# A change to a kernel

A Trainium2 kernel in raw Bass. Each change is traced through the code before it is run; then its result is given, and at the end why.

## The inputs

From the reference program:

~~~python
D_MODEL = 1024
BATCH = 1
SEQ = 256
DEPTH = 1
N_META = 16
GRID_W = 64
Q_BLOCK = 128
HEAD_DIM = 64
ROPE_THETA = 10000.0
EPS = 1e-6
A_HEADS = 8
A_KV_HEADS = 2
A_GROUP = A_HEADS // A_KV_HEADS
A_WIDTH = A_HEADS * HEAD_DIM
A_KV_WIDTH = A_KV_HEADS * HEAD_DIM
B_HEADS = 4
B_VDIM = 2 * HEAD_DIM
B_WIDTH = B_HEADS * B_VDIM
MIX_WIDTH = A_WIDTH + B_WIDTH
IN_WIDTH = A_WIDTH + 2 * A_KV_WIDTH + 3 * B_WIDTH
D_FF = -(-8 * D_MODEL // (3 * 256)) * 256
GMLP_WIDTH = 512
GMLP_GROUPS = 4
GMLP_GROUP_DIM = GMLP_WIDTH // GMLP_GROUPS
CHUNK = 128
ATTN_PATTERNS = ((128, 1), (512, 4), (2048, 16))
N_ATTN_GROUPS = len(ATTN_PATTERNS)
HEADS_PER_GROUP = 4
HEAD_DIM_2 = 128
ATTN_GROUP_WIDTH = HEADS_PER_GROUP * HEAD_DIM_2
ATTN_WIDTH = N_ATTN_GROUPS * ATTN_GROUP_WIDTH
ROPE_DIM = HEAD_DIM_2 // 4
ROPE_THETA_2 = 500000.0
N_BRANCHES = 2
D_FF_2 = 4 * D_MODEL
D_IN = 2 * GMLP_WIDTH + 3 * ATTN_WIDTH + N_BRANCHES * D_MODEL
NORM_EPS = 1e-6
MASK_VALUE = -1e30
def setup_inputs(seed=0):
    out = dict(first_inputs(seed))
    for name, value in second_inputs(seed + 1).items():
        if name != "x":
            out[name + "_2"] = value
    return out
def setup_inputs(seed=0):
    import zlib
    import numpy as np
    out = dict(_drawn_inputs(seed))
    spreads = {}
    factors = {'a_q_norm_g': 6.855,
     'a_k_norm_g': 6.075,
     'b_lambda_k1': 8.0,
     'b_lambda_q2': 8.0,
     'b_gate_2': 8.0,
     'ln_v_bias_2': 6.886,
     'b_spatial_2': 2.885}
    for name, (base, spread) in spreads.items():
        noise = np.random.default_rng([zlib.crc32(name.encode()), seed]).standard_normal(out[name].shape)
        drawn = base * np.exp(spread * noise) if base else spread * noise
        out[name] = __import__('jax').numpy.asarray(drawn.astype(out[name].dtype))
    for name, factor in factors.items():
        out[name] = (out[name] * factor).astype(out[name].dtype)
    return out
~~~

## The kernel

This version passes the check below. Parts that the changes do not touch are left out, as marked.

~~~python
import math
from collections import namedtuple
from contextlib import ExitStack
import numpy as np
import concourse.bass as bass
from concourse import mybir
F32 = mybir.dt.float32
F32R = mybir.dt.float32r
ALU = mybir.AluOpType
ACT = mybir.ActivationFunctionType
AX = mybir.AxisListType.X
P = 128
# ... lines 13 to 25 left out
D_FF = -(-8 * D // (3 * 256)) * 256
# ... lines 27 to 34 left out
PAIRS1, PAIRS2 = D_FF // (2 * P), D_FF2 // (2 * P)
# ... lines 36 to 44 left out
    half = HD // 2
# ... lines 46 to 103 left out
class Weights:
    def __init__(self, a):
        self.fills, self.first, self.per, self.cols = [], {}, {}, {}
# ... lines 107 to 114 left out
        for h, name in enumerate(("oa", "ob")):
            self.slab((name, 0), a["w_out"][0][h * WIDE:(h + 1) * WIDE, :], 4, D)
        for f in range(2 * PAIRS1):
            self.first["up1", f] = len(self.fills)
            for w in range(2):
                self.fills.append([(lambda raw: raw, a["up1"][f, :, w, :])])
# ... lines 121 to 135 left out
        for f in range(2 * PAIRS2):
            self.first["up2", f] = len(self.fills)
            self.fills.append([(lambda raw: raw, a["up2"][f])])
        self.pairs = [a["down1"][i] for i in range(PAIRS1)] + [a["down2"][i] for i in range(PAIRS2)]
        self.slot, self.before, held = [], [], [None] * SLOTS
        up1, z, up2 = self.first["up1", 0], self.first["z", 1], self.first["up2", 0]
        for k in range(len(self.fills)):
            if k < up1:
                s = k % SLOTS
            elif k < z:
                s = up1 % SLOTS + k - up1 if k < up1 + 4 else (k - up1) % 4
            elif k < up2:
                s = (k - z) % SLOTS
            else:
                s = (up2 - z) % SLOTS + k - up2 if k < up2 + 4 else (k - up2) % 4
# ... lines 151 to 154 left out
        for k, pieces in enumerate(self.fills):
# ... lines 156 to 166 left out
        self.first[name], self.per[name] = len(self.fills), per
# ... lines 168 to 175 left out
        return (S.w_cut_pool if k in self.by_pool else S.w_cut), self.n_cut[k]
# ... lines 177 to 182 left out
w_landed0 w_landed1 w_landed2 w_landed3 w_rounded w_cut w_cut_pool w_used bank_done
# ... lines 184 to 189 left out
meta_copied meta_summed vb0_done vb1_done va_done
heads_turned heads_rounded heads_cut
scored maxed exped weighed_b gathered turned copied attended meta_weighed squared_b mean_b root_b scaled_b normed_a
# ... lines 193 to 199 stand in the diff
merged_a merged_b scale_squared scale_shrunk post_squared post_mean post_root post_scaled x_posted
vector_step pool_step
""".split()
# ... lines 203 to 206 left out
        T = Names()
        sems = {name: ctx.enter_context(nc.semaphore(name)) for name in SEMAPHORES}
        S = Semaphores(w_landed=[sems[f"w_landed{r}"] for r in range(RAW_SLOTS)],
                       x_landed=[sems[f"x_landed{t}"] for t in range(TILES)],
                       turned_landed=[sems[f"turned_landed{n}"] for n in range(KC // 2)],
                       post_landed=[sems[f"post_landed{t}"] for t in range(TILES)],
                       stored=[sems[f"stored{t}"] for t in range(TILES)],
                       pair_landed=[sems[f"pair_landed{n}"] for n in range(2)],
# ... lines 215 to 217 left out
        W = Weights(a)
# ... lines 219 to 223 left out
def allocate(nc, ctx, T):
    def sb(name, shape, dt=F32, c=ctx):
        return c.enter_context(nc.sbuf_tensor(name, shape, dt))
    T.psum = ctx.enter_context(nc.psum_tensor("psum", [P, 8, WIDE], F32))
    T.bank = [T.psum[:, n, :] for n in range(8)]
    T.w_raw = sb("w_raw", [P, RAW_SLOTS, SLOT])
    T.w_hi = sb("w_hi", [P, SLOTS, SLOT], F32R)
    T.w_lo = sb("w_lo", [P, SLOTS, SLOT], F32R)
    T.x = sb("x", [P, TILES, D])
    T.tmp = sb("tmp", [P, TILES, D])
    T.gains = sb("gains", [P, 4, KC])
    T.stat = sb("stat", [P, 32])
    T.half_neg = sb("minus_half", [P, 2 * 8])
    T.row_scale = sb("row_scale", [P, 4, TILES])
    T.small = sb("small", [P, SMALL])
    T.ident = T.small[:, 0:P]
    T.subln = T.small[:, P:P + 1]
    T.h_hi = sb("h_hi", [P, KC, SEQ], F32R)
    T.h_lo = sb("h_lo", [P, KC, SEQ], F32R)
    one = ExitStack()
    T.xm = sb("xm", [META, D], c=one)
    T.rope1m = sb("rope1m", [META, 4, HD], c=one)
    T.vectors = sb("vectors", [P, VECTORS], c=one)
    T.rope1 = T.vectors[:, 0:TILES * 4 * HD].rearrange("p (t k d) -> p t k d", t=TILES, k=4)
    T.hg = T.vectors[:, TILES * 4 * HD:(TILES + 1) * 4 * HD].rearrange("p (n d) -> p n d", n=4)
    T.lamv = T.vectors[:, (TILES + 1) * 4 * HD:VECTORS].rearrange("p (n d) -> p n d", n=4)
    T.meta_stack = sb("meta_stack", [P, KC, 32 + META], F32R, c=one)
    T.squares = sb("squares", [P, 2, WIDE], c=one)
    T.r_meta = sb("row_scale_meta", [META, 1], c=one)
    T.lamp = sb("lam_products", [P, 2, HD], c=one)
    T.lam = sb("lam", [P, 4], c=one)
    T.rg = sb("rope_gain", [P, TILES, 4, 2, HD], c=one)
    T.rgm = sb("rope_gain_meta", [META, 4, 2, HD], c=one)
    T.part = sb("rope_part", [P, 2, WIDE], c=one)
    T.head_ss = sb("head_square_sums", [P, 6, 2 * 8], c=one)
    T.low, T.kbm_raw = T.xm[:, 0:WIDE], T.xm[:, WIDE:D]
    T.kvm_raw = sb("kv_meta_raw", [META, 2 * KVW], c=one)
    T.qn, T.kb = T.tmp[:, :, 0:WIDE], T.tmp[:, :, WIDE:D]
    T.kbm = sb("kb_meta", [META, WIDE], c=one)
    T.vb = sb("vb", [P, TILES, WIDE], c=one)
    T.vbm = sb("vb_meta", [META, WIDE], c=one)
    T.partm = T.vbm
    T.ka1 = sb("ka_once", [P, TILES, KVW], c=one)
    T.ka = sb("ka", [P, TILES, 2 * KVW], c=one)
    T.kam1 = sb("ka_meta_once", [META, KVW], c=one)
    T.kam = sb("ka_meta", [META, 2 * KVW], c=one)
    T.va = sb("va", [P, TILES, KVW], c=one)
    T.qT = {c: sb(f"q{c}T", [P, 4, SEQ], F32R, c=one) for c in "ab"}
    T.qT_lo = {c: sb(f"q{c}T_lo", [P, 4, SEQ], F32R, c=one) for c in "ab"}
    T.kT = {c: sb(f"k{c}T", [P, n, KEYS], F32R, c=one) for c, n in (("a", 2), ("b", 4))}
    T.kT_lo = {c: sb(f"k{c}T_lo", [P, n, KEYS], F32R, c=one) for c, n in (("a", 2), ("b", 4))}
    T.maps = sb("maps1", [P, TILES, 8, KEYS], c=one)
    T.xt = T.maps[:, 0]
    T.meta_t = T.maps[:, 1, 0, 0:KC * META].rearrange("p (c n) -> p c n", c=KC)
    T.den = sb("den1", [P, 2, TILES, 8], c=one)
    T.nmax = sb("nmax1", [P, 2, TILES, 8], c=one)
    T.rden = sb("rden1", [P, TILES, 8], c=one)
    T.ratio = sb("b_ratio", [P, TILES, B_HEADS], c=one)
    T.pT = sb("maps_turned", [P, 2, 2, SEQ], c=one)
    T.meta_maps = T.squares[:, 1, 0:TILES * P].rearrange("p (t n) -> p t n", t=TILES)
    T.pTm = {"a": T.squares[:, 0, 0:SEQ], "b": T.squares[0:B_HEADS * META, 0, 0:SEQ]}
    T.vmD = {"a": sb("v_meta_blocks_a", [P, WIDE], c=one), "b": sb("v_meta_blocks_b", [B_HEADS * META, WIDE], c=one)}
    T.b_den = sb("b_den", [P, TILES, B_HEADS], c=one)
    T.b_ss = sb("b_square_sums", [P, TILES, B_HEADS], c=one)
    one.close()
    T.bg = [sb(f"b_gate{h}", [P, D]) for h in range(2)]
    T.ln = sb("ln_v", [P, 2, GMLP])
    T.mask = sb("mask", [P, 2 * SEQ + 2 * P])
    T.rope2 = sb("rope2", [P, TILES, 2, ROPE2])
    T.wspT = sb("w_spatial_T", [P, TILES, TILES, GROUPS, P])
    T.bsp = sb("b_spatial", [P, TILES, GROUPS])
    ffn = ExitStack()
    T.rows = sb("up_rows", [P, 2, WIDE], c=ffn)
    T.spread = sb("spread", [P, SEQ], c=ffn)
    T.hbuf = sb("hidden", [P, 2, 8, P], c=ffn)
    T.hid_hi = sb("hidden_hi", [P, 2, 7, P], F32R, c=ffn)
    T.hid_lo = sb("hidden_lo", [P, 2, 7, P], F32R, c=ffn)
    sb("apart", [P, SEQ], c=ffn)
    T.pair_raw = [sb("pair_raw", [P, 3, WIDE], c=ffn)[:], T.tmp[:].rearrange("p t (h n) -> p (t h) n", h=2)[:, 0:3, :]]
    T.pair_t = sb("pair_sums", [P, 2, 2, WIDE], c=ffn)
    T.form = {1: [T.tmp[:, n // 2, n % 2 * WIDE:(n % 2 + 1) * WIDE] for n in range(4)] + [T.pair_t[:, 1, 0, :]],
              2: [T.pair_raw[0][:, n, :] for n in range(3)] + [T.pair_t[:, 0, n, :] for n in range(2)]}
    T.pair_hi = [T.w_hi[:, 4:8, :].rearrange("p s n -> p (s n)")[:, 0:7 * WIDE].rearrange("p (m n) -> p m n", n=WIDE),
                 sb("pair_hi", [P, 7, WIDE], F32R, c=ffn)]
    T.pair_lo = [T.w_lo[:, 4:8, :].rearrange("p s n -> p (s n)")[:, 0:7 * WIDE].rearrange("p (m n) -> p m n", n=WIDE),
                 sb("pair_lo", [P, 7, WIDE], F32R, c=ffn)]
    T.last = {(0, 0): T.form[2][2], (0, 1): T.form[2][3], (1, 0): T.form[2][0], (1, 1): T.form[2][4]}
    ffn.close()
    T.ffn_rows = sb("ffn_rows", [P, TILES, WIDE])
# ... lines 313 to 329 left out
CUT = {"mixa": 0, "mixb": 2, "h2": 4, "h3": 8, "ya": 12, "yb": 14, "merged": 16, "h4": 20}
NORM = {"h2": 0, "h3": 4, "h4": 8}
# ... lines 332 to 337 left out
CONST_DMAS = 9
# ... lines 339 to 345 left out
PASSES = {name: ((0, 0, 4), (1, 0, 5)) for name in ("qb", "kb", "vb")}
PASSES["oa"] = ((0, 0, 3), (1, 0, 6), (0, 1, 3), (1, 1, 6))
PASSES["ob"] = ((0, 0, 0), (1, 0, 1), (0, 1, 2), (1, 1, 3))
# ... lines 349 to 358 stand in the diff
def pairs_summed(q):
    return q - (q > LAST1)
def pairs_used(q):
    return q - (q >= LAST1) - (q > LAST1)
def pair_loads(q):
    return 16 * sum(pair_place(p)[1] == pair_place(q)[1] for p in range(q + 1))
def pair_adds(q):
    return 16 * sum(pair_place(p)[1] == pair_place(q)[1] for p in range(q + 1) if p not in (LAST1, LAST2))
def pair_place(q):
    i = q if q <= LAST1 else q - FIRST2
# ... lines 369 to 380 left out
def sync_program(nc, a, out, T, S, W):
# ... lines 382 to 384 left out
    for k, pieces in enumerate(W.fills):
# ... lines 386 to 407 left out
def tensor_program(nc, T, S, W):
# ... lines 409 to 412 left out
    def chunk(x_hi, x_lo, k, c, per, kc, outs, width, first, last):
        w_hi, w_lo = w(T.w_hi, k, c, per), w(T.w_lo, k, c, per)
        for t in range(TILES):
            for n, (x, y) in enumerate(((x_hi, w_hi), (x_hi, w_lo), (x_lo, w_hi))):
                for h, b in enumerate(outs[t]):
# ... lines 418 to 420 left out
    def slab(name, chunks, outs, x_hi=T.h_hi, x_lo=T.h_lo, ready=None, meta=None, between=None):
        per = W.per[name]
        width = min(SLOT // per, WIDE)
        for j in range(chunks // per):
# ... lines 425 to 433 left out
            if meta is not None:
                if j == 0:
                    pe.wait_ge(S.meta_stacked, 1)
                for c in range(per):
                    kc = j * per + c
                    for n, half in enumerate((T.w_hi, T.w_lo)):
                        mm = pe.matmul(bank[meta][0:32 + META, 0:width], T.meta_stack[:, kc, :], w(half, k, c, per),
                                       start=kc == 0 and n == 0, stop=kc == chunks - 1 and n == 1)
            mm.then_inc(S.w_used, 1)
            if between is not None and (j, per - 1) in between:
                between[j, per - 1]()
    def first_chunk(kc):
# ... lines 446 to 458 left out
        if c == 1:
            mm.then_inc(S.w_used, 1)
# ... lines 461 to 466 left out
    def slab_by_bank(name, chunks, banks, x_hi=T.h_hi, x_lo=T.h_lo, ready=None, free=None):
        per, k0 = W.per[name], W.first[name]
        for n_bank, (t, h, b) in enumerate(banks):
            if free is not None:
                pe.wait_ge(*free[n_bank])
            for n_c in range(chunks):
# ... lines 473 to 480 left out
                if n_bank == len(banks) - 1 and c == per - 1:
                    mm.then_inc(S.w_used, 1)
            if n_bank < len(banks) - 1:
                mm.then_inc(S.bank_done, 1)
    def piece(name, n_pass, j):
# ... lines 486 to 502 left out
        if n_pass == (1 if name == "qb" else 2):
            mm.then_inc(S.w_used, 1)
        elif j == 3:
            mm.then_inc(S.bank_done, 1)
    def out_piece(name, n_pass, j):
        k, (t, h, b) = W.first[name, 0] + j, PASSES[name][n_pass]
        if j == 0 and (name == "oa" and n_pass > 1 or name == "ob" and b == SUMS["a"][0]):
            pe.wait_ge(S.x_added, n_pass - 1 if name == "oa" else 3)
# ... lines 511 to 521 left out
        if n_pass == 3:
            mm.then_inc(S.w_used, 1)
        elif j == 3:
            mm.then_inc(S.bank_done, 1)
    def turn_pairs(src, pairs, banks, waits):
        for t in range(TILES):
            for sem, n in waits[t]:
                pe.wait_ge(sem, n)
            for p, b in zip(pairs, banks):
                for j in range(2):
                    c = 2 * p + j
                    tr = pe.transpose(bank[b][:, j * SEQ + t * P:j * SEQ + (t + 1) * P],
                                      src[:, t, c * P:(c + 1) * P], ident[:])
                if t == TILES - 1:
                    tr.then_inc(S.cut_turned, 1)
# ... lines 537 to 791 left out
    def up_chunk(k, kc, out, passes=(0, 1, 2), last_pass=2):
        cols = slice(kc * P, (kc + 1) * P)
        w_hi, w_lo = T.w_hi[:, W.slot[k], cols], T.w_lo[:, W.slot[k], cols]
        for n, (x, y) in enumerate(((w_hi, T.h_hi), (w_hi, T.h_lo), (w_lo, T.h_hi))):
# ... lines 796 to 798 left out
    def up_group(k, out):
# ... lines 800 to 802 left out
        mm.then_inc(S.w_used, 1)
    def up_first(name, ready, rounded, spread, right=None):
        k0 = W.first[name, 0]
        for s, two in ((0, 0), (1, 0), (0, 1), (1, 1), (2, 0), (2, 1), (3, 0), (3, 1)):
# ... lines 807 to 817 left out
            for c in range(2):
                for k in ks:
                    mm = up_chunk(k, 2 * s + c, bank[4 + k - k0][:, 0:SEQ], (1,), 1)
                    if 2 * s + c == KC - 1:
                        mm.then_inc(S.w_used, 1)
# ... lines 823 to 827 left out
    def down(q, products, first=False, last=False):
        buf, i = pair_place(q)
        pe.wait_ge(S.hidden_cut, q + 1)
        for n_product, p in enumerate(products):
            x, y, b = PRODUCT[p]
            pe.wait_ge(S.pair_cut, pair_parts(q) + NEEDS[p])
            x_hi, x_lo = T.hid_hi[:, i, x - 1, :], T.hid_lo[:, i, x - 1, :]
            y_hi, y_lo = T.pair_hi[buf][:, y, :], T.pair_lo[buf][:, y, :]
            for n, (u, v) in enumerate(((x_hi, y_hi), (x_hi, y_lo), (x_lo, y_hi))):
                mm = pe.matmul(bank[b][:], u, v, start=first and n == 0, stop=last and n == 2)
            if last:
                mm.then_inc(S.product_done, 1)
        if products == LATE:
            mm.then_inc(S.pair_used, 1)
    def down_quarters(block, some):
        q = (LAST1, LAST2)[block - 1]
        buf, i = pair_place(q)
        pe.wait_ge(S.hidden_cut, q + 1)
        pe.wait_ge(S.pair_cut, pair_parts(q) + 2)
        for t, half, b in some:
            if b == 7:
                pe.wait_ge(S.up_taken, 2 * PAIRS1 if block == 1 else 2 * PAIRS1 + PAIRS2)
            for c in range(2):
# ... lines 851 to 853 left out
                for n, (u, v) in enumerate(((x_hi, y_hi), (x_hi, y_lo), (x_lo, y_hi))):
                    mm = pe.matmul(bank[b][:], u, v, start=b == 7 and c == 0 and n == 0, stop=c == 1 and n == 2)
            mm.then_inc(S.quarter_done, 1)
    up_first("up1", CUT["h2"], NORM["h2"], True, turn_x_right)
    up_two(W.first["up1", 2], 3)
    pe.wait_ge(S.up_taken, 2)
    up_two(W.first["up1", 3], 7)
    up_two(W.first["up1", 4], 6)
    for i in range(2, PAIRS1):
        if i == 2:
            pe.wait_ge(S.spread_copied, 1)
        else:
            pe.wait_ge(S.up_taken, 2 * i)
            up_two(W.first["up1", 2 * i], 7)
        down(i - 2, EARLY, first=i == 2)
        pe.wait_ge(S.up_taken, 4 if i == 2 else 2 * i + 1)
        up_two(W.first["up1", 2 * i + 1], 7)
        if i == 2:
            pe.wait_ge(S.up_taken, 5)
        down(i - 2, LATE, first=i == 2)
# ... lines 874 to 880 stand in the diff
            pe.wait_ge(*((S.v_gelued, 2) if g == 0 else (S.rows2_copied, 4 * g)))
        elif kind == "k" and g == 0:
            pe.wait_ge(S.u_done, 2)
# ... lines 884 to 891 left out
    def product_piece(kind, g, j):
# ... lines 893 to 896 left out
        if kind == "o" or (kind, g) == ("z", 1):
            name = "merged" if kind == "o" else "h3"
            for passes in ((0, 1), (2,)):
                for c in range(2):
                    if passes == (0, 1):
                        pe.wait_ge(*((S.norm_rounded, NORM["h3"] + j + 1) if name == "h3" and c == 0 else
# ... lines 903 to 905 left out
                    for t in range(TILES):
                        kc, x = 2 * j + c, (T.h_hi, T.h_lo)
                        mm = by_chunk(kc, kc == KC - 1, w(T.w_hi, k, c, 2), w(T.w_lo, k, c, 2), *x, kc, t, bank[banks[t]][:],
                                      passes)
            mm.then_inc(S.w_used, 1)
            return
        for c in range(2):
            kc = 2 * j + c
            mm = chunk(T.h_hi, T.h_lo, k, c, 2, kc, ((banks[0],), (banks[1],)), WIDE, kc == 0, kc == KC - 1)
        mm.then_inc(S.w_used, 1)
    def spatial():
        pe.wait_ge(S.v_done, 2)
        pe.wait_ge(S.consts_landed, 16 * CONST_DMAS)
        pe.wait_ge(S.cut_done, CUT["h3"] + 4)
# ... lines 920 to 934 left out
    def raw_scores(n):
# ... lines 936 to 949 left out
        for t in range(TILES):
            for i, (x_, y) in enumerate(((T.q2T, T.q2T), (T.q2T, T.q2T_lo), (T.q2T_lo, T.q2T))):
# ... lines 952 to 954 left out
    def turn_u():
        pe.wait_ge(S.heads_rounded, HEADS["k", 2] + 2)
        turn_pairs(T.u_rows, (0, 1), (6, 7), [[(S.gated_u, 2)], ()])
# ... lines 958 to 969 left out
    def attend2(n):
# ... lines 971 to 976 left out
        for kc, (g, keys) in enumerate(((0, 0), (0, 1), (1, t), (2, t))):
# ... lines 978 to 980 left out
    def a_piece(j):
# ... lines 982 to 987 left out
        chunk(T.f_hi, T.f_lo, k, 0, 1, j, ((0, 1), (2, 3)), WIDE, j == 0, j == 3).then_inc(S.w_used, 1)
    def turn_yb():
        pe.wait_ge(S.copied2_act, 4)
        pe.wait_ge(S.copied2_dve, 4)
        turn_pairs(T.qk["q"], (0, 1), (4, 5), [[(S.yb_done, 8)], ()])
    def by_pass(name, k, per, j, hi, lo, n_pass, last_pass, kc, kcs, t, h, b):
# ... lines 994 to 997 left out
        if n_pass == last_pass:
            mm.then_inc(S.w_used, 1)
# ... lines 1000 to 1023 left out
    def o1_piece(t, j):
# ... lines 1025 to 1027 left out
        if t == 0:
            pe.wait_ge(*W.cut(S, k))
            pe.wait_ge(S.cut_done, CUT["merged"] + j + 1)
# ... lines 1031 to 1037 stand in the diff
    product_piece("z", 1, 2)
    product_piece("z", 1, 3)
    product_piece("z", 0, 0)
# ... lines 1041 to 1180 left out
    for i in range(2, PAIRS2):
        if i > 2:
            pe.wait_ge(S.up_taken, 2 * PAIRS1 + i)
            up_two(W.first["up2", 2 * i], 7)
        else:
            pe.wait_ge(S.up_taken, 2 * PAIRS1 + 2)
        down(FIRST2 + i - 2, EARLY, first=i == 2)
        if i == 2:
            pe.wait_ge(S.up_taken, 2 * PAIRS1 + 3)
# ... lines 1190 to 1193 left out
def scalar_program(nc, a, out, T, S, W):
# ... lines 1195 to 1199 left out
    def round_to(end):
        for k in range(at.k, min(end, len(W.fills))):
            if W.before[k] is not None:
                act.wait_ge(S.w_used, W.before[k] + 1)
            if k == W.first["z", 0]:
                act.wait_ge(S.quarter_done, 4)
# ... lines 1206 to 1208 left out
    def round_fill(k):
        assert k == at.k
        round_to(k + 1)
    def round_pairs(name, pairs, banks, gain, out):
        for n, (p, b) in enumerate(zip(pairs, banks)):
            act.wait_ge(S.cut_turned, CUT[name] + (p - 2 if name == "mixb" else p) + 1)
            c = 2 * p
            if gain is None:
                act.activation(out[:, c:c + 2, :], bank[b][:].rearrange("p (c n) -> p c n", c=2),
                               ACT.Copy).then_inc(S.cut_rounded, 1)
            else:
                u = act.activation(out[:, c, :], bank[b][:, 0:SEQ], ACT.Copy, scale=gain(2 * p))
                if name in NORM:
                    u.then_inc(S.norm_rounded, 1)
                act.activation(out[:, c + 1, :], bank[b][:, SEQ:2 * SEQ], ACT.Copy,
                               scale=gain(2 * p + 1)).then_inc(S.cut_rounded, 1)
# ... lines 1225 to 1268 left out
    def round_first(c):
        act.wait_ge(S.turned_landed[c // 2], 16)
        act.activation(T.h_hi[:, c, :], T.xt[:, c, 0:SEQ], ACT.Copy, scale=T.gains[:, 0, c:c + 1]).then_inc(S.first_rounded, 1)
# ... lines 1272 to 1286 left out
    def square_x(n, t):
        act.wait_ge(*((S.x_landed[t], 16) if n == 0 else (S.x_added, 7 + t)))
# ... lines 1289 to 1293 left out
    def square_tile(name, i, b):
        act.wait_ge(S.x_root, 1)
        if name in ("qa", "ka"):
            act.wait_ge(S.w_used, W.used("qa" if name == "qa" else "kva"))
        elif (name, i) == ("qb", 1):
            act.wait_ge(S.w_used, W.used("qb"))
# ... lines 1300 to 1302 left out
    def copy_kva_meta():
        act.wait_ge(S.w_used, W.used("kva"))
        act.wait_ge(S.meta_root, 1)
        copy_meta(7, 2 * KVW)
    def copy_kb_meta():
        act.wait_ge(S.w_used, W.used("kb"))
        act.wait_ge(S.meta_summed, 1)
        copy_meta(7, WIDE)
    def copy_vb_meta():
        act.wait_ge(S.w_used, W.used("vb"))
# ... lines 1313 to 1315 left out
    def take_va(t):
        act.wait_ge(S.x_root, 1)
        act.wait_ge(S.w_used, W.used("kva"))
# ... lines 1319 to 1351 left out
    gain = lambda n: lambda c: T.gains[:, n, c:c + 1]
# ... lines 1353 to 1481 left out
    def round_pair(q, part):
        buf, i = pair_place(q)
        if part == 0:
            act.wait_ge(S.pair_landed[i], pair_loads(q))
            if q == 1:
                act.wait_ge(S.w_used, W.first["up1", 2])
            elif q == FIRST2:
                act.wait_ge(S.quarter_done, 4)
            elif q == FIRST2 + 1:
                act.wait_ge(S.w_used, W.first["up2", 4])
            elif q > 1:
                act.wait_ge(S.pair_used, pairs_used(q - 1))
        elif part == 1:
            act.wait_ge(S.pair_added[i], pair_adds(q))
        else:
            act.wait_ge(S.pair_summed, pairs_summed(q) + 1)
        places, src = ((slice(0, 3), T.pair_raw[i]), (slice(3, 5), T.pair_t[:, i]),
                       (slice(5, 7), T.pair_raw[i][:, 0:3:2, :]))[part]
        act.activation(T.pair_hi[buf][:, places, :], src, ACT.Copy).then_inc(S.pair_rounded, 1)
    def round_quarters(q, part):
        buf, i = pair_place(q)
        if part == 0:
            act.wait_ge(S.pair_landed[i], pair_loads(q))
            act.wait_ge(S.pair_used, pairs_used(q - 1))
        else:
            act.wait_ge(S.twice_landed[i], pair_loads(q))
        places, src = ((slice(0, 3), T.pair_raw[i]), (slice(3, 4), T.pair_t[:, i, 0:1, :]))[part]
        act.activation(T.pair_hi[buf][:, places, :], src, ACT.Copy).then_inc(S.pair_rounded, 1)
    def round_hidden(q):
        i = pair_place(q)[1]
        if q == FIRST2:
            act.wait_ge(S.quarter_done, 4)
        elif q == FIRST2 + 1:
            act.wait_ge(S.quarter_done, 4)
        elif q > 1:
            act.wait_ge(S.pair_used, pairs_used(q - 1))
        if q in (LAST1, LAST2):
            act.wait_ge(S.hidden_done, 2 * PAIRS1 if q == LAST1 else 2 * PAIRS1 + PAIRS2)
# ... lines 1520 to 1523 left out
    def take_up(j):
        act.wait_ge(S.w_used, W.first["up1", j] + 2)
# ... lines 1526 to 1532 left out
    def copy_first(block):
        act.wait_ge(S.pair_cut, pair_parts((LAST1, LAST2)[block - 1]))
        act.wait_ge(S.product_done, len(MIXED) * (block - 1) + 1)
        act.activation(T.form[block][0], bank[2][:], ACT.Copy).then_inc(S.first_copied, 1)
    f = W.first["up1", 0]
# ... lines 1538 to 1544 left out
    for i in range(1, PAIRS1):
        round_pair(i - 1, 0)
        take_up(2 * i)
        round_fill(f + 4 * i + 4)
        silu(2 * i)
        round_fill(f + 4 * i + 5)
# ... lines 1551 to 1566 stand in the diff
        act.activation(T.tmp[:, t, :], T.x[:, t, :], ACT.Square, accum_out=T.row_scale[:, 2, t:t + 1]).then_inc(S.x_squared, 1)
    def gelu(n, t):
        dst, done = ((T.ffn_rows, S.v_gelued), (T.u_rows, S.u_done))[n]
        act.wait_ge(S.w_used, W.used(("z", 1 - n)))
# ... lines 1571 to 1573 left out
    def take_rows(kind, g, t):
        act.wait_ge(S.w_used, W.used((kind, g)))
# ... lines 1576 to 1584 left out
    def take_v(g):
        act.wait_ge(S.w_used, W.used(("v", g)))
# ... lines 1587 to 1599 left out
    def round_ya(p):
        act.wait_ge(S.scored2, HEADS2 * NG)
        round_pairs("ya", (p,), (6 + p,), None, T.f_hi)
# ... lines 1603 to 1607 left out
    def round_yb(p):
        act.wait_ge(S.w_used, W.used(("a", 0)))
        round_pairs("yb", (p,), (4 + p,), None, T.f_hi)
    def round_merged(p):
        round_pairs("merged", (p,), (p,), None, T.h_hi)
# ... lines 1613 to 1616 left out
    def square_out(t, half):
        done = (S.w_used, W.used(("o", half))) if half == 0 or t == 1 else (S.bank_done, BANKS["o1"] + 1)
        post_square(0, t, half, OUT2[half][t], done, SHRINK)
    def round_h4(p):
        act.wait_ge(S.w_used, W.used(("o", 1)))
        round_pairs("h4", (p,), (p,), gain(3), T.h_hi)
# ... lines 1623 to 1753 left out
    round_fill(W.first["up2", 0] + 0)
    round_merged(3)
    round_fill(W.first["up2", 0] + 1)
# ... lines 1757 to 1771 stand in the diff
        src = T.psum[:, 4 + 2 * i:6 + 2 * i, 0:SEQ] if i < 2 else halves(3 if i == 2 else 7)
        act.activation(T.rows[:, i % 2, :].rearrange("p (c n) -> p c n", c=2), src, ACT.Relu).then_inc(S.up_taken, 1)
    def square_hidden(i):
        q = FIRST2 + i
        act.wait_ge(S.up_taken, 2 * PAIRS1 + i + 1)
        act.wait_ge(S.hidden_cut, q - 1)
        act.activation(T.hbuf[:, pair_place(q)[1], 0:4, :], T.rows[:, i % 2, :].rearrange("p (m n) -> p m n", n=P),
                       ACT.Square).then_inc(S.hidden_done, 1)
    def square_last(n, t, half, src):
        act.wait_ge(S.scale_shrunk, 1)
        act.wait_ge(S.formed, n + 1)
        act.activation(T.rows[:, half, :], src, ACT.Square, scale=T.stat[:, 8 + t:9 + t],
                       accum_out=T.stat[:, 4 + 2 * t + half:5 + 2 * t + half]).then_inc(S.post_squared, 1)
    f = W.first["up2", 0]
    round_fill(f + 4)
    round_pair(FIRST2, 0)
    round_fill(f + 5)
    round_pair(FIRST2, 1)
    round_pair(FIRST2, 2)
    take_hidden(0)
    take_hidden(1)
    square_hidden(0)
    square_hidden(1)
# ... lines 1795 to 1800 stand in the diff
        if i < PAIRS2:
            round_pair(q, 0)
            round_hidden(q)
            round_pair(q, 1)
# ... lines 1805 to 1812 stand in the diff
            for part in range(2):
                round_quarters(q, part)
            round_hidden(q)
    copy_first(2)
    for n, (t, half, _) in enumerate(QUARTERS[2]):
# ... lines 1818 to 1820 left out
def vector_program(nc, T, S, W):
    dve, bank = nc.vector, T.bank
    at = Names()
    at.k, at.step = 0, 0
    def step(ins):
        at.step += 1
        ins.then_inc(S.vector_step, 1)
    def own():
        dve.wait_ge(S.vector_step, at.step)
    def cut_to(end):
        for k in range(at.k, min(end, len(W.fills))):
            if k not in W.by_pool:
                dve.wait_ge(S.w_rounded, k + 1)
                dve.tensor_tensor(T.w_lo[:, W.slot[k], :], T.w_raw[:, k % RAW_SLOTS, :], T.w_hi[:, W.slot[k], :],
                                  ALU.subtract).then_inc(S.w_cut, 1)
        at.k = max(at.k, end)
    def cut_fill(k):
        while at.k in W.by_pool:
            at.k += 1
        assert k == at.k
        cut_to(k + 1)
    def cut_pairs(name, pairs, banks, gain, hi, lo):
        for n, (p, b) in enumerate(zip(pairs, banks)):
            dve.wait_ge(S.cut_rounded, CUT[name] + (p - 2 if name == "mixb" else p) + 1)
            c = 2 * p
            if gain is None:
                dve.tensor_tensor(lo[:, c:c + 2, :], bank[b][:].rearrange("p (c n) -> p c n", c=2), hi[:, c:c + 2, :],
                                  ALU.subtract).then_inc(S.cut_done, 1)
            else:
                for j in range(2):
                    u = dve.scalar_tensor_tensor(lo[:, c + j, :], bank[b][:, j * SEQ:(j + 1) * SEQ], gain(c + j),
                                                 hi[:, c + j, :], ALU.mult, ALU.subtract)
                u.then_inc(S.cut_done, 1)
# ... lines 1854 to 1894 left out
    def cut_heads(outs):
        for lo, src, hi, n in outs:
            dve.wait_ge(S.heads_rounded, n)
            dve.tensor_tensor(lo, src, hi, ALU.subtract).then_inc(S.heads_cut, 1)
# ... lines 1899 to 1906 left out
    def cut_first(c):
        dve.wait_ge(S.turned_landed[c // 2], 16)
        dve.wait_ge(S.first_rounded, c + 1)
        dve.scalar_tensor_tensor(T.h_lo[:, c, :], T.xt[:, c, 0:SEQ], T.gains[:, 0, c:c + 1], T.h_hi[:, c, :], ALU.mult,
                                 ALU.subtract).then_inc(S.first_cut, 1)
    def cut_half(i):
# ... lines 1913 to 1917 left out
        dve.tensor_tensor(T.w_lo[:, 0, half], T.w_raw[:, 0, half], T.w_hi[:, 0, half], ALU.subtract).then_inc(
# ... lines 1919 to 1926 left out
    def cut_meta():
        dve.wait_ge(S.meta_rounded, 1)
        dve.tensor_tensor(T.meta_stack[:, :, 32:32 + META], T.meta_t[:], T.meta_stack[:, :, 0:META],
                          ALU.subtract).then_inc(S.meta_stacked, 1)
# ... lines 1931 to 2049 left out
    def add_out(name, n):
        t, half, b = PASSES[name][n]
        cols = slice(half * WIDE, (half + 1) * WIDE)
        dve.wait_ge(*((S.bank_done, BANKS[name] + n + 1) if n < 3 else (S.w_used, W.used((name, 0)))))
        if name == "ob":
            dve.wait_ge(S.x_added, n + 1)
        dve.tensor_tensor(T.x[:, t, cols], T.x[:, t, cols], bank[b][:], ALU.add).then_inc(S.x_added, 1)
    gain = lambda n: lambda c: T.gains[:, n, c:c + 1]
# ... lines 2058 to 2222 left out
    def cut_pair(q, part):
        buf, i = pair_place(q)
        dve.wait_ge(S.pair_rounded, pair_parts(q) + part + 1)
        places, src = ((slice(0, 3), T.pair_raw[i]), (slice(3, 5), T.pair_t[:, i]),
                       (slice(5, 7), T.pair_raw[i][:, 0:3:2, :]))[part]
        dve.tensor_tensor(T.pair_lo[buf][:, places, :], src, T.pair_hi[buf][:, places, :], ALU.subtract).then_inc(S.pair_cut, 1)
    def cut_quarters(q, part):
        buf, i = pair_place(q)
        dve.wait_ge(S.pair_rounded, pair_parts(q) + part + 1)
        places, src = ((slice(0, 3), T.pair_raw[i]), (slice(3, 4), T.pair_t[:, i, 0:1, :]))[part]
        dve.tensor_tensor(T.pair_lo[buf][:, places, :], src, T.pair_hi[buf][:, places, :], ALU.subtract).then_inc(S.pair_cut, 1)
    def sum_pair(q):
        i = pair_place(q)[1]
        dve.wait_ge(S.pair_cut, pair_parts(q) + 1)
        dve.wait_ge(S.pair_added[i], pair_adds(q))
        step(dve.tensor_tensor(T.pair_raw[i][:, 0, :], T.pair_t[:, i, 0, :], T.pair_raw[i][:, 1, :], ALU.add))
    def sum_pair_rest(q):
        i = pair_place(q)[1]
        own()
        dve.tensor_tensor(T.pair_raw[i][:, 2, :], T.pair_raw[i][:, 0, :], T.pair_raw[i][:, 2, :],
                          ALU.add).then_inc(S.pair_summed, 1)
    def sum_hidden(q, done):
# ... lines 2245 to 2248 left out
        step(dve.tensor_tensor(h[:, 4:6, :], h[:, 0:1, :].broadcast_to([P, 2, P]), h[:, 1:3, :], ALU.subtract))
    def sum_hidden_2(q):
        h = T.hbuf[:, pair_place(q)[1]]
        own()
        step(dve.tensor_tensor(h[:, 6, :], h[:, 1, :], h[:, 5, :], ALU.subtract))
    def sum_hidden_3(q):
        h = T.hbuf[:, pair_place(q)[1]]
        own()
        dve.tensor_tensor(h[:, 7, :], h[:, 3, :], h[:, 6, :], ALU.subtract).then_inc(S.hidden_summed, 1)
    def cut_hidden(q):
        i, n = pair_place(q)[1], 4 if q in (LAST1, LAST2) else 7
        dve.wait_ge(S.hidden_rounded, q + 1)
        dve.tensor_tensor(T.hid_lo[:, i, 0:n, :], T.hbuf[:, i, 8 - n if n == 7 else 0:8 if n == 7 else 4, :],
                          T.hid_hi[:, i, 0:n, :], ALU.subtract).then_inc(S.hidden_cut, 1)
# ... lines 2263 to 2276 left out
    f = W.first["up1", 0]
# ... lines 2278 to 2284 left out
    for i in range(1, PAIRS1):
# ... lines 2286 to 2292 left out
        times_up(2 * i)
        sum_pair_rest(i - 1)
        cut_fill(f + 4 * i + 5)
# ... lines 2296 to 2308 stand in the diff
        step(dve.tensor_tensor(dst, bank[src][:], plus, op))
    def form_minus(block, n, src, minus, dst):
        dve.wait_ge(S.product_done, len(MIXED) * (block - 1) + n)
        step(dve.scalar_tensor_tensor(dst, bank[src][:], -1.0, minus, ALU.mult, ALU.subtract))
    r2 = [T.row_scale[:, 1, t:t + 1] for t in range(TILES)]
    def add_x(src, t, half):
        cols = slice(half * WIDE, (half + 1) * WIDE)
        return dve.scalar_tensor_tensor(T.x[:, t, cols], src, r2[t], T.x[:, t, cols], ALU.mult, ALU.add)
    p1, u, v21, v22, v12 = T.form[1]
    dve.wait_ge(S.first_copied, 1)
    form(1, 2, 3, p1, u, ALU.subtract)
# ... lines 2320 to 2337 stand in the diff
    def centre_v(t):
        dve.wait_ge(S.v_gelued, t + 1)
        step(dve.bn_stats(bn[:, t, 0:6], v_rows[:, t, :]))
        own()
        step(dve.bn_aggr(bn[:, t, 6:8], bn[:, t, 0:6]))
        own()
        dve.tensor_scalar(bn[:, t, 7:8], bn[:, t, 7:8], 1.0, EPS, ALU.mult, ALU.add).then_inc(S.v_mean, 1)
    def scale_v(t):
        dve.wait_ge(S.v_root, t + 1)
        dve.tensor_scalar(v_rows[:, t, :], v_rows[:, t, :], bn[:, t, 6:7], bn[:, t, 7:8],
                          ALU.subtract, ALU.mult).then_inc(S.v_centred, 1)
    def gate_u(t):
        dve.wait_ge(S.u_done, t + 1)
        dve.wait_ge(S.consts_landed, 16 * CONST_DMAS)
# ... lines 2352 to 2357 left out
    def rotate_rows(kind, g, t):
# ... lines 2359 to 2361 left out
        if before + t == 0:
            dve.wait_ge(S.consts_landed, 16 * CONST_DMAS)
# ... lines 2364 to 2369 left out
        step(dve.tensor_tensor(T.rot[:, 1, :, half:ROPE2], r[:, :, 0:half], tab(1, half, ROPE2), ALU.mult))
        own()
# ... lines 2372 to 2375 left out
    def take_v1(g):
        dve.wait_ge(S.w_used, W.used(("v", g)))
# ... lines 2378 to 2394 left out
    def all_max(t):
        dve.wait_ge(S.gmax_done, 4 + t + 1)
        step(dve.tensor_tensor(T.smax[:, 0, t, :], T.gmax[:, 0, t, :], T.gmax[:, 1, t, :], ALU.min))
        own()
        dve.tensor_tensor(T.smax[:, 0, t, :], T.smax[:, 0, t, :], T.gmax[:, 2, t, :], ALU.min).then_inc(S.smax_done, 1)
    def sum_gate(j, t):
        dst, cols = (T.tmp, T.g_b)[j // 2], slice((j % 2) * WIDE, (j % 2 + 1) * WIDE)
        dve.wait_ge(S.w_used, W.used(("g", j)))
# ... lines 2403 to 2413 left out
    def scale_yb(n):
        t, h = n // HEADS2, n % HEADS2
        if h == 0:
            dve.wait_ge(S.exped2, HEADS2 * (t + 1))
            dve.wait_ge(S.heads_turned, HEADS["q", 2] + 2)
            step(dve.reciprocal(T.smax[:, 2, t, :], T.smax[:, 1, t, :]))
            own()
# ... lines 2421 to 2423 left out
    def cut_ya(p):
        cut_pairs("ya", (p,), (6 + p,), None, T.f_hi, T.f_lo)
    def merge_a(t, half):
        cols = slice(half * WIDE, (half + 1) * WIDE)
        dve.wait_ge(S.w_used, W.used(("a", 0)))
# ... lines 2429 to 2432 left out
    def merge_b(n):
# ... lines 2434 to 2437 left out
        dve.wait_ge(*((S.bank_done, BANKS["b"] + 1 + n) if n < 3 else (S.w_used, W.used(("b", 0)))))
# ... lines 2439 to 2614 left out
    cut_fill(W.first["o", 1] + 1)
    merge_b(3)
    cut_fill(W.first["o", 1] + 2)
# ... lines 2618 to 2634 stand in the diff
    cut_fill(f + 4)
    cut_pair(FIRST2, 0)
    sum_pair(FIRST2)
    cut_fill(f + 5)
    sum_pair_rest(FIRST2)
    cut_pair(FIRST2, 1)
    cut_pair(FIRST2, 2)
    sum_hidden(FIRST2, 2 * PAIRS1 + 1)
    sum_hidden_2(FIRST2)
    sum_hidden_3(FIRST2)
    cut_fill(f + 6)
    cut_hidden(FIRST2)
    cut_fill(f + 7)
    for i in range(2, PAIRS2 + 1):
        q = FIRST2 + i - 1
        k = f + 2 * i + 4
        if i < PAIRS2:
            sum_hidden(q, 2 * PAIRS1 + i)
# ... lines 2653 to 2664 left out
        else:
            for part in range(2):
                cut_quarters(q, part)
# ... lines 2668 to 2675 left out
    def end_last(n):
        t, half, b = QUARTERS[2][n]
        dve.wait_ge(S.quarter_done, 4 + n + 1)
        own()
        dve.tensor_tensor(T.last[t, half], bank[b][:], T.last[t, half], ALU.add).then_inc(S.formed, 1)
    def scale_last(n):
        t, half, _ = QUARTERS[2][n]
        cols = slice(half * WIDE, (half + 1) * WIDE)
        dve.wait_ge(S.formed, n + 1)
        u = dve.scalar_tensor_tensor(T.tmp[:, t, cols], T.last[t, half], scale[t], T.bg[1][:, cols], ALU.mult, ALU.mult)
        if half == 1:
            u.then_inc(S.post_scaled, 1)
    p1, u, v21, v22, v12 = T.form[2]
    dve.wait_ge(S.first_copied, 2)
# ... lines 2690 to 2698 stand in the diff
    end_last(1)
    scale_last(1)
    post_mean(1, 0)
# ... lines 2702 to 2708 left out
def pool_program(nc, a, T, S, W):
    pool = nc.gpsimd
    at = Names()
    at.step = 0
    def step(ins):
        at.step += 1
        ins.then_inc(S.pool_step, 1)
    def own():
        pool.wait_ge(S.pool_step, at.step)
# ... lines 2718 to 2720 left out
    def cut(k):
        pool.wait_ge(S.w_rounded, k + 1)
        pool.tensor_tensor(T.w_lo[:, W.slot[k], :], T.w_raw[:, k % RAW_SLOTS, :], T.w_hi[:, W.slot[k], :],
                           ALU.subtract).then_inc(S.w_cut_pool, 1)
# ... lines 2725 to 2736 left out
    def head_root(name, t=0):
# ... lines 2738 to 2741 left out
        step(pool.tensor_scalar(ss, ss, scale, bias, ALU.mult, ALU.add))
        own()
# ... lines 2744 to 2746 left out
        step(root(ss))
        own()
        pool.wait_ge(S.x_root, 1)
        pool.tensor_tensor(ss, ss, T.row_scale[:, 0, t:t + 1].broadcast_to([P, heads]), ALU.mult).then_inc(S.rope_root, 1)
    def meta_rows(name, place, raw, once, dsts):
# ... lines 2752 to 2754 left out
        step(table(tab, T.rope1m[:], ROPE_KIND[name]))
        pool.wait_ge(S.meta_summed, place)
        own()
# ... lines 2758 to 2761 left out
        step(u)
        own()
        step(pool.tensor_tensor(once, once, part, ALU.add))
        ss = head_root(name)
        pool.wait_ge(S.rope_root, ROPE_BEFORE[name] + 1)
        own()
# ... lines 2768 to 2834 left out
    assert len(two) == CONST_DMAS
    def load_const(n):
        dst, src = two[n]
        pool.wait_ge(S.w_used, W.first["up1", 2 + 2 * n])
        pool.dma_start(dst, src, allow_slow_non_contiguous=True).then_inc(S.consts_landed, 16)
    def load_twice(q):
        i, n = pair_place(q)[1], 1 if q in (LAST1, LAST2) else 2
        if q == 0:
            pool.wait_ge(S.cut_done, CUT["h2"] + 4)
        elif q == FIRST2:
            pool.wait_ge(S.attended2, TILES * HEADS2)
            pool.wait_ge(S.x_added, 12)
        elif q not in (1, FIRST2 + 1):
            pool.wait_ge(S.pair_cut, pair_parts(q - 2) + 2)
        pool.dma_start(T.pair_t[:, i, 0:n, :], W.pairs[q][:, 3:4, :].broadcast_to([P, n, WIDE])).then_inc(S.twice_landed[i], 16)
    def load_pair(q):
        i = pair_place(q)[1]
        if q == 1:
            pool.wait_ge(S.x_squared, 4)
        elif q == FIRST2 + 1:
            pool.wait_ge(S.x_squared, 8)
        elif q not in (0, FIRST2):
            pool.wait_ge(S.pair_cut, pair_parts(q - 1))
        pool.dma_start(T.pair_raw[i], W.pairs[q][:, 0:3, :]).then_inc(S.pair_landed[i], 16)
    def add_pair(q):
# ... lines 2860 to 2875 stand in the diff
    for t in range(TILES):
        pool.wait_ge(S.v_mean, t + 1)
        root(T.bn[:, t, 7:8]).then_inc(S.v_root, 1)
# ... lines 2879 to 2882 left out
    pool.wait_ge(S.gate_summed, 4)
    pool.dma_start(T.bg[0][:], a["norm_mix_post_2"][0:1, :].broadcast_to([P, D])).then_inc(S.post_landed[0], 16)
    for k in range(W.first["o", 0] + 2, W.first["o", 0] + 4):
# ... lines 2886 to 2905 stand in the diff
_INS = ["meta_tokens", "w_in", "w_out", "w_in_2", "b_gate_2", "ln_v_gain_2", "ln_v_bias_2", "w_branch_a_2", "w_branch_b_2",
        "w_out_2", "norm_mix_post_2", "norm_mlp_post_2"]
def kernel(**inputs):
# ... lines 2909 to 2918 left out
~~~

## The check

Each version is built for the chip and then run in the instruction-level simulator with its race detector on. The run must end, and the outputs must be finite and agree with the reference within bounds. A version can fail by a data race, a semaphore race, a deadlock, NaN or inf, wrong values, a read of memory that it has not written, or a refusal by the build. The simulator fills memory that was never written with NaN and refuses most reads of bytes that still belong to an earlier tile.

## Change 1, to the kernel above

~~~diff
--- before.py
+++ after.py
@@ -193,7 +193,7 @@
 inverted_a ratio_b dens_b summed_b
 x_added
 spread_done spread_copied gate_scaled acted hidden_done hidden_rounded hidden_cut hidden_summed up_taken
-pair_landed0 pair_landed1 twice_landed0 twice_landed1 pair_added0 pair_added1 pair_summed pair_rounded pair_cut pair_used product_done quarter_done first_copied formed
+pair_landed0 pair_landed1 twice_landed0 twice_landed1 pair_added0 pair_added1 pair_summed pair_rounded pair_cut pair_used product_done quarter_done first_copied mixed_read formed
 v_gelued v_centred v_mean v_root v_scaled v_done u_done spatial_done gated_u
 rows2_copied rows2_done v2_act v2_dve scored2 masked gmax_done smax_done
 exped2 turned2 copied2_act copied2_dve attended2 yb_done gate_summed sigmoided
@@ -349,10 +349,10 @@
 B_PASSES = ((0, 0, 6), (1, 0, 7), (0, 1, 4), (1, 1, 5))
 OUT2 = {0: (6, 7), 1: (4, 5)}
 BANKS = {"qb": 0, "kb": 1, "vb": 3, "oa": 5, "ob": 8, "b": 11, "o1": 14}
-PRODUCT = {1: (1, 0, 2), 2: (3, 2, 0), 3: (7, 1, 1), 4: (2, 6, 6), 5: (5, 3, 5), 6: (6, 5, 3), 7: (4, 4, 4)}
+PRODUCT = {1: (1, 0, 2), 2: (3, 2, 0), 3: (7, 1, 5), 4: (2, 6, 6), 5: (5, 3, 1), 6: (6, 5, 3), 7: (4, 4, 4)}
 EARLY, LATE, MIXED, OWN = (1, 2, 3), (7, 5, 6, 4), (1, 6, 7, 5), (4, 2, 3)
 NEEDS = {1: 1, 2: 1, 3: 1, 7: 2, 5: 2, 6: 3, 4: 3}
-QUARTERS = {1: ((0, 0, 6), (1, 0, 0), (1, 1, 1), (0, 1, 7)), 2: ((0, 0, 6), (0, 1, 7), (1, 0, 0), (1, 1, 1))}
+QUARTERS = {1: ((0, 0, 6), (1, 0, 0), (1, 1, 5), (0, 1, 7)), 2: ((0, 0, 6), (0, 1, 7), (1, 0, 0), (1, 1, 5))}
 LAST1, FIRST2, LAST2 = PAIRS1 - 1, PAIRS1, PAIRS1 + PAIRS2 - 1
 def pair_parts(q):
     return 3 * q - (q > LAST1) - (q > LAST2)
@@ -874,7 +874,7 @@
     down(LAST1 - 1, MIXED, last=True)
     down(LAST1 - 1, OWN)
     down_quarters(1, QUARTERS[1][:3])
-    turn_pairs(T.x, (0, 1), (5, 6), [[(S.x_added, 9)], [(S.x_added, 10)]])
+    turn_pairs(T.x, (0, 1), (4, 6), [[(S.x_added, 9)], [(S.x_added, 10)]])
     down_quarters(1, QUARTERS[1][3:])
     def free2(kind, g):
         if kind == "q":
@@ -1031,7 +1031,7 @@
         by_pass("o", k, 2, j, T.h_hi, T.h_lo, t, 1, 2 * j, KC, t, 0, OUT2[1][t])
     def turn_h4(half, t):
         turn_tile(T.x, (2 * half, 2 * half + 1), (2 * half, 2 * half + 1), t, (S.x_posted, 2 * t + half + 1))
-    pe.wait_ge(S.x_added, 11)
+    pe.wait_ge(S.mixed_read, 1)
     product_piece("z", 1, 0)
     turn_pairs(T.x, (2, 3), (2, 3), [[(S.x_added, 12)], ()])
     product_piece("z", 1, 1)
@@ -1551,16 +1551,17 @@
         round_hidden(i - 1)
         round_pair(i - 1, 1)
         round_pair(i - 1, 2)
-        if i == LAST1:
-            round_quarters(LAST1, 0)
-            round_quarters(LAST1, 1)
         take_up(2 * i + 1)
         round_fill(f + 4 * i + 6)
         silu(2 * i + 1)
-        round_fill(f + 4 * i + 7)
+        if i < LAST1:
+            round_fill(f + 4 * i + 7)
+    round_quarters(LAST1, 0)
+    round_quarters(LAST1, 1)
     round_hidden(LAST1)
     copy_first(1)
-    round_pairs("h3", (0, 1), (5, 6), gain(2), T.h_hi)
+    round_fill(f + 4 * PAIRS1 + 3)
+    round_pairs("h3", (0, 1), (4, 6), gain(2), T.h_hi)
     round_pairs("h3", (2, 3), (2, 3), gain(2), T.h_hi)
     def square_x3(t):
         act.wait_ge(S.x_added, 12)
@@ -1757,15 +1758,15 @@
     square_out(0, 0)
     square_out(0, 1)
     square_out(1, 0)
+    round_fill(W.first["up2", 0] + 2)
+    round_fill(W.first["up2", 0] + 3)
     square_out(1, 1)
     square_x4(0)
-    round_fill(W.first["up2", 0] + 2)
     round_h4(0)
     round_h4(1)
     round_h4(2)
     square_x4(1)
     round_h4(3)
-    round_fill(W.first["up2", 0] + 3)
     def take_hidden(i):
         act.wait_ge(S.w_used, W.first["up2", 2 * i + 1] + 1)
         act.wait_ge(S.hidden_done, 2 * PAIRS1 + max(0, i - 1))
@@ -1795,6 +1796,8 @@
     round_fill(f + 6)
     round_hidden(FIRST2)
     round_fill(f + 7)
+    take_hidden(2)
+    square_hidden(2)
     for i in range(2, PAIRS2 + 1):
         q = FIRST2 + i - 1
         k = f + 2 * i + 4
@@ -1805,8 +1808,9 @@
             if k < len(W.fills):
                 round_fill(k)
             round_pair(q, 2)
-            take_hidden(i)
-            square_hidden(i)
+            if i > 2:
+                take_hidden(i)
+                square_hidden(i)
             if k < len(W.fills):
                 round_fill(k + 1)
         else:
@@ -2296,13 +2300,13 @@
         cut_hidden(i - 1)
         cut_pair(i - 1, 1)
         cut_pair(i - 1, 2)
-        if i == LAST1:
-            cut_quarters(LAST1, 0)
-            cut_quarters(LAST1, 1)
         scale_gate(2 * i + 1)
         cut_fill(f + 4 * i + 6)
         times_up(2 * i + 1)
-        cut_fill(f + 4 * i + 7)
+        if i < LAST1:
+            cut_fill(f + 4 * i + 7)
+    cut_quarters(LAST1, 0)
+    cut_quarters(LAST1, 1)
     cut_hidden(LAST1)
     def form(block, n, src, plus, dst, op=ALU.add):
         dve.wait_ge(S.product_done, len(MIXED) * (block - 1) + n)
@@ -2320,18 +2324,24 @@
     step(add_x(p1, 1, 0))
     own()
     form_minus(1, 3, 4, u, v21)
-    form(1, 4, 5, u, v12)
     own()
     step(add_x(v21, 0, 0))
-    form(1, 4, 5, v21, v22, ALU.subtract)
-    step(add_x(v12, 1, 1))
-    own()
-    step(add_x(v22, 0, 1))
-    for n, (t, half, b) in enumerate(QUARTERS[1]):
+    def end_x(n):
+        t, half, b = QUARTERS[1][n]
         dve.wait_ge(S.quarter_done, n + 1)
         own()
         add_x(bank[b][:], t, half).then_inc(S.x_added, 1)
-    cut_pairs("h3", (0, 1), (5, 6), gain(2), T.h_hi, T.h_lo)
+    form(1, 4, 1, u, v12)
+    end_x(0)
+    end_x(1)
+    dve.tensor_tensor(v22, bank[1][:], v21, ALU.subtract).then_inc(S.mixed_read, 1)
+    step(add_x(v12, 1, 1))
+    dve.wait_ge(S.mixed_read, 1)
+    step(add_x(v22, 0, 1))
+    end_x(2)
+    end_x(3)
+    cut_fill(W.first["up1", 0] + 4 * PAIRS1 + 3)
+    cut_pairs("h3", (0, 1), (4, 6), gain(2), T.h_hi, T.h_lo)
     cut_pairs("h3", (2, 3), (2, 3), gain(2), T.h_hi, T.h_lo)
     r3 = [T.row_scale[:, 2, t:t + 1] for t in range(TILES)]
     v_rows, bn = T.ffn_rows, T.bn
@@ -2618,17 +2628,17 @@
     cut_merged(2)
     cut_fill(W.first["o", 1] + 3)
     cut_merged(3)
+    cut_fill(W.first["up2", 0] + 0)
+    cut_fill(W.first["up2", 0] + 1)
     post_out(0)
     add_out2(0)
-    cut_fill(W.first["up2", 0] + 0)
-    cut_fill(W.first["up2", 0] + 1)
+    cut_fill(W.first["up2", 0] + 2)
     post_out(1)
     add_out2(1)
     cut_h4(0)
     cut_h4(1)
-    cut_fill(W.first["up2", 0] + 2)
+    cut_fill(W.first["up2", 0] + 3)
     cut_h4(2)
-    cut_fill(W.first["up2", 0] + 3)
     cut_h4(3)
     mean_rows(3)
     f = W.first["up2", 0]
@@ -2690,9 +2700,9 @@
     form(2, 2, 3, p1, u, ALU.subtract)
     own()
     form_minus(2, 3, 4, u, v21)
-    form(2, 4, 5, u, v12)
+    form(2, 4, 1, u, v12)
     own()
-    form(2, 4, 5, v21, v22, ALU.subtract)
+    form(2, 4, 1, v21, v22, ALU.subtract)
     dve.wait_ge(S.post_landed[1], 16)
     end_last(0)
     scale_last(0)
@@ -2860,16 +2870,21 @@
         i = pair_place(q)[1]
         pool.wait_ge(S.twice_landed[i], pair_loads(q))
         pool.dma_start(T.pair_t[:, i], W.pairs[q][:, 0:2, :], accum_op=ALU.add).then_inc(S.pair_added[i], 16)
-    for q in range(2):
+    load_twice(0)
+    load_pair(0)
+    load_twice(1)
+    add_pair(0)
+    add_pair(1)
+    load_pair(1)
+    load_const(0)
+    for q in range(2, PAIRS1):
         load_twice(q)
         load_pair(q)
-    for q in range(2, PAIRS1 + 1):
-        add_pair(q - 2)
-        if q < PAIRS1:
-            load_twice(q)
-            load_pair(q)
-        if q - 2 < CONST_DMAS:
-            load_const(q - 2)
+        if q < LAST1:
+            add_pair(q)
+        if q - 1 < CONST_DMAS:
+            load_const(q - 1)
+    assert CONST_DMAS <= PAIRS1 - 1
     pool.wait_ge(S.x_mean, 3)
     root(T.row_scale[:, 2, :]).then_inc(S.x_root, 1)
     pool.wait_ge(S.consts_landed, 16 * CONST_DMAS)
@@ -2886,20 +2901,23 @@
         cut(k)
     pool.wait_ge(S.gate_summed, 8)
     pool.dma_start(T.bg[1][:], a["norm_mlp_post_2"][0:1, :].broadcast_to([P, D])).then_inc(S.post_landed[1], 16)
+    pool.wait_ge(S.w_used, W.first["o", 1])
     load_twice(FIRST2)
     load_pair(FIRST2)
+    load_twice(FIRST2 + 1)
     add_pair(FIRST2)
+    add_pair(FIRST2 + 1)
     for t in range(TILES):
         pool.wait_ge(S.post_mean, t + 1)
         root(T.stat[:, 4 + 2 * t:5 + 2 * t]).then_inc(S.post_root, 1)
     pool.wait_ge(S.x_mean, 4)
     root(T.row_scale[:, 3, :]).then_inc(S.x_root, 1)
-    load_twice(FIRST2 + 1)
     load_pair(FIRST2 + 1)
-    for q in range(FIRST2 + 1, LAST2):
-        add_pair(q)
-        load_twice(q + 1)
-        load_pair(q + 1)
+    for q in range(FIRST2 + 2, LAST2 + 1):
+        load_twice(q)
+        load_pair(q)
+        if q < LAST2:
+            add_pair(q)
     for t in range(TILES):
         pool.wait_ge(S.post_mean, 2 + t + 1)
         root(T.stat[:, 4 + 2 * t:5 + 2 * t]).then_inc(S.post_root, 1)
~~~

### Trace

1. Hunks in order.
- A new semaphore `mixed_read`.
- `PRODUCT`: product 3 moves from bank 1 to 5 and product 5 from 5 to 1. The (1,1) quarter moves to bank 5 in both blocks.
- PE: the first h3 transposes move from banks (5, 6) to (4, 6), and the wait before `z` becomes `mixed_read` 1.
- ACT: `round_quarters(LAST1)` leaves the loop, one fill moves behind `copy_first(1)`, h3 banks follow, and up2 fills +2, +3 and `take_hidden(2)`/`square_hidden(2)` come earlier.
- DVE: matching moves, plus `end_x` interleaved with the forms.
- Pool: `add_pair` follows its own `load_twice`, constants load one trip earlier, and the second block prefetches pair `FIRST2 + 1` behind a new `w_used` wait.

2. Sizes. D_FF = 2816, so PAIRS1 = 11 and LAST1 = 10. D_FF2 = 4096, so PAIRS2 = 16, FIRST2 = 11, LAST2 = 26. `up1` has two fills per f, 44 in all, so `z` 1 is f+44 to f+47.

3. Can product 3 start in bank 5 at i = 2? `up_first` filled banks 4 to 7. PE has passed `pe.wait_ge(S.up_taken, 2)`, the same wait that frees bank 7 for `up_two`. The body of `take_up` is left out, but both takes precede that count. Product 5 then starts in bank 1 after the wait for `spread_copied`, later than the old product 3 did. In block 2, `take_hidden(0)` reads banks 4 and 5, and PE waits for `2 * PAIRS1 + 2` before EARLY. Both starts are ordered.

4. Does every product reach the right consumer? MIXED (1, 6, 7, 5) finishes banks 2, 3, 4, 1, read by `copy_first`, `form(...,3)`, `form_minus(...,4)` and `form(...,1)`, with counts 1 to 4. OWN (4, 2, 3) goes to 6, 0, 5, where the quarters accumulate: (0,0,6), (1,0,0), (1,1,5). Product 3 used to share bank 1 with (1,1); now both are in 5. The arithmetic is unchanged.

5. DVE at the end of block 1. v12 is formed by `step`. `end_x(0)` waits for quarter 1, runs `own()`, which also covers `add_x(v21, 0, 0)`, and gives `x_added` 9. `end_x(1)` gives 10. The v22 subtract reads bank 1 and v21 and raises `mixed_read`, which `own()` does not count. The Trainium skill's VectorE page says DRAIN does not make a same-engine read after write safe, so a wait is needed before v22 is read: `dve.wait_ge(S.mixed_read, 1)` stands directly before `add_x(v22, 0, 1)`. `add_x(v12, 1, 1)` is covered by the earlier `own()`. `end_x(2)` and `end_x(3)` own both steps, then add (1,1) and (0,1).

6. PE transposes of x into banks 4 and 6. Tile 0 waits for `x_added` 9: x (0,0) is final, bank 6 has just been read by that instruction, and bank 4 was read by the earlier `form_minus`. Tile 1 waits for 10, x (1,0). Bank 5 is still unread then, which is why 4 replaces it. Quarter four uses bank 7.

7. Is `mixed_read` enough where `x_added` 11 stood? The banks of `z` 1 are chosen in left-out lines. When it fires, DVE has read banks 6, 0, 3, 4 and 1, and ACT has read 2. Only 5 and 7 wait for `x_added` 11 and 12. The old wait for 11 covered banks 0 and 1 with h3 in 5 and 6, and bank 7 needed 12, so `z` 1 could not have used 5, 6 or 7 safely; banks 2 and 3 take the h3 transposes next, and 0 and 1 remain natural. `z` 0 follows the wait for `x_added` 12 and the use of all h3 cuts, so banks 4, 5 and 7 are free by then.

8. Deadlock over f+47? ACT rounds f+44 to f+46 in trip i = 10, then the quarters, the hidden, `copy_first(1)`, then f+47. DVE cuts f+47 after `end_x(3)`, needing quarter 4. PE needs the quarter cuts, x and `up_taken` for that, not f+47. It first needs f+47 in `product_piece("z", 1, 3)`. No cycle appears. Fill indices stay consecutive on both engines.

9. Moved quarters. ACT now runs `take_up(21)`, f+46 and `silu(21)` first. DVE's `times_up(21)` precedes `cut_quarters` likewise. `round_quarters` waits for `pair_used` 9, given by pair 8's LATE. `copy_first(1)` waits for `pair_cut` 30, so pair 9's raw data in `tmp` is finished.

10. Pool, block 1. Start: twice 0, raw 0, twice 1, adds 0 and 1, raw 1 (`x_squared` 4), constant 0. q = 2: twice waits for `pair_cut` 2, raw for 3, add for `twice_landed[0]` 32, constant 1. q = 9: twice waits for 23, raw for 24, constant 8 for `up1` 17 used. That needs ACT only up to `take_up(16)`, behind `round_pair(7, 0)`, already loaded. q = 10: twice waits for 26, raw for 27, no add. Constants 0 to 8 are all issued. Can constant 0 overwrite live attention data, now that it no longer follows pair 0's cuts? Its own wait for `up1` 2 follows `up_first`, which uses the h2 halves made after the attention. The range is past use.

11. DMA counts. `twice_landed[i]` is waited for by its add before the next load of that parity; q = 10 is waited for by ACT. `pair_added[i]` is consumed before `pair_cut` permits the next twice. No two DMAs on one semaphore fill each other's count.

12. Pool, block 2. `load_twice(12)` has no wait of its own and used to come after `x_mean` 4. It overwrites `pair_t[:, 1]`. v12 lived there: `add_x(v12)` is before `x_added` 12, which `load_twice(FIRST2)` waits for. The attention buffers that overlay these bytes are declared in left-out lines. The new wait for `W.first["o", 1]` implies all `o` 0 pieces, hence all merged cuts and gates, are finished. Whether a later post-norm square writes there cannot be read here. The wait needs no later Pool instruction: the Pool cuts of `o` 0 stand above it. Then q = 13 to 26 loads, with adds to 25, as before.

13. Earlier up2 fills. Raw slots +2 and +3 reuse those of `o` 1 +2 and +3 (four raw slots by `w_landed0..3`), cut by DVE before `post_out(0)`. DVE's cut of +2 before `post_out(1)` needs only ACT past `square_out(1, 0)`. Both advance.

14. `take_hidden(2)` waits for the third up2 group, which PE must issue before its loop since i = 2 issues none there, and `hidden_done` 23. `square_hidden(2)` writes `hbuf` 0 after `hidden_cut` 12, which is `cut_hidden(FIRST2)`; ACT's `round_hidden(FIRST2)` comes earlier, and DVE reaches that cut without later ACT work. `sum_hidden(12)` waits for 24, already given.

15. Weighing. Bank swaps, step counts and Pool order all close on printed waits. The riskiest new access is the early write of `pair_t[:, 1]`, closed as far as visible by `pool.wait_ge(S.w_used, W.first["o", 1])` with `x_added` 12; next is bank 1 under `z` 1, closed by `pe.wait_ge(S.mixed_read, 1)`. The forecast is a pass, with a residual chance of a race on an overlaid buffer.

Verdict before the run: it passes the check (chance of passing: 80 in 100).

### Result

The version passed the check. It also gave the right result on a Trainium2 chip.

## Why change 1 passed

A near version failed with a data race:

~~~text
PsumBankConflict: PSUM bank conflict (core 0): PE WRITE(psum) and the earlier DVE READ(psum) both use PSUM bank 1, partitions 0-31, and nothing orders them: the earlier instruction is DVE instruction #383 and engine PE is only synchronized with DVE instructions through #382.
Prior Instruction I-7697 : DVE TensorTensor wait:S[product_done]>=4 out=[dt.float32@tmp_set+1536:[[2048, 128], [1, 512]]] in=[dt.float32@psum_set+512:[[4096, 128], [1, 512]], dt.float32@tmp_set+1024:[[2048, 128], [1, 512]]] op=AluOpType.subtract  update:S[vector_step]++1
[cut]
~~~

From that version to this one:

~~~diff
--- before.py
+++ after.py
@@ -194,5 +194,5 @@
 x_added
 spread_done spread_copied gate_scaled acted hidden_done hidden_rounded hidden_cut hidden_summed up_taken
-pair_landed0 pair_landed1 twice_landed0 twice_landed1 pair_added0 pair_added1 pair_summed pair_rounded pair_cut pair_used product_done quarter_done first_copied formed
+pair_landed0 pair_landed1 twice_landed0 twice_landed1 pair_added0 pair_added1 pair_summed pair_rounded pair_cut pair_used product_done quarter_done first_copied mixed_read formed
 v_gelued v_centred v_mean v_root v_scaled v_done u_done spatial_done gated_u
 rows2_copied rows2_done v2_act v2_dve scored2 masked gmax_done smax_done
@@ -1032,4 +1032,5 @@
     def turn_h4(half, t):
         turn_tile(T.x, (2 * half, 2 * half + 1), (2 * half, 2 * half + 1), t, (S.x_posted, 2 * t + half + 1))
+    pe.wait_ge(S.mixed_read, 1)
     product_piece("z", 1, 0)
     turn_pairs(T.x, (2, 3), (2, 3), [[(S.x_added, 12)], ()])
@@ -2334,7 +2335,7 @@
     end_x(0)
     end_x(1)
-    form(1, 4, 1, v21, v22, ALU.subtract)
+    dve.tensor_tensor(v22, bank[1][:], v21, ALU.subtract).then_inc(S.mixed_read, 1)
     step(add_x(v12, 1, 1))
-    own()
+    dve.wait_ge(S.mixed_read, 1)
     step(add_x(v22, 0, 1))
     end_x(2)
~~~

The easiest place to break is PSUM bank 1 at the end of block 1. Product 5 now ends there, so two DVE instructions read it: `form(1, 4, 1, u, v12)` and the v22 subtract. The subtract comes after `end_x(1)`, while PE's tile-1 transposes need only `x_added` 10, which `end_x(1)` gives. PE could therefore reach `product_piece("z", 1, 0)` before the subtract has read.

The near version had no wait before that piece. Its message names DVE #383, which reads `psum_set+512` (bank 1) and `tmp_set+1024` (v21) and writes `tmp_set+1536` (v22), and says PE is synchronized only through #382, the place of `end_x(1)`. The PE write is not named; it is likely the first `z` 1 product.

Here the subtract raises `mixed_read`, and `pe.wait_ge(S.mixed_read, 1)` holds PE back. The kernel before used `pe.wait_ge(S.x_added, 11)`, which followed its bank 1 reads. The deciding rule, that two engines on one bank and quadrant must be ordered, is in the message and the Trainium skill's PSUM page.

The increment replaced a `vector_step`, and the `own()` before `add_x(v22, 0, 1)` is gone. `dve.wait_ge(S.mixed_read, 1)` before `add_x(v22, 0, 1)` covers v22.

The trace in hindsight. The forecast was right. Step 7 decided it, with step 5 for v22 on DVE. Recounted: `z` 1 is f+44 to f+47, `pair_cut` waits are 2 and 3 at q = 2, 23 and 24 at q = 9, 26 and 27 at q = 10, and `take_hidden(2)` waits for `hidden_done` 23. Step 7 inferred the banks of `z` 1 from left-out lines; the message confirms a PE write to bank 1. Steps 12, 13 and 14 also leaned on left-out lines: the overlay under `pair_t[:, 1]`, the fill order behind the raw slots and the third up2 group. The passing run shows no race there in the simulator, and the chip run gave the right result. Step 15 ranked bank 1 second, though it is where the near version broke.

To carry over. When a PSUM result moves to another bank or its readers are reordered, find each engine's last reader of each bank and check that the next PE write there is ordered after it, for instance by a wait on an increment from that reader or from a later compute instruction of its engine. If that increment replaces a step-counter one, check that same-engine readers of its output wait on the new semaphore or on a later increment that covers it.
